# A change to a kernel

A Trainium2 kernel in raw Bass. Each change is traced through the code before it is run; then its result is given, and at the end why.

## The inputs

From the reference program:

~~~python
D_MODEL = 1024
BATCH = 1
SEQ = 512
DEPTH = 1
HEAD_DIM = 64
A_Q_HEADS = 6
A_KV_HEADS = 2
A_GROUPS = A_Q_HEADS // A_KV_HEADS
B_Q_HEADS = 6
B_KV_HEADS = 2
B_GROUPS = B_Q_HEADS // B_KV_HEADS
M_HEADS = 4
N_MEM = 256
GRID_W = 64
Q_BLOCK = 128
WINDOW = 128
ROPE_THETA = 10000.0
N_BRANCHES = 3
N_EXPERTS = 32
TOP_K = 4
D_EXPERT = D_MODEL
SWIGLU_ALPHA = 1.702
SWIGLU_LIMIT = 7.0
MOE_BLOCK = 128
EPS = 1e-6
A_Q = A_Q_HEADS * HEAD_DIM
A_KV = A_KV_HEADS * HEAD_DIM
B_Q = B_Q_HEADS * HEAD_DIM
B_KV = B_KV_HEADS * HEAD_DIM
M_Q = M_HEADS * HEAD_DIM
GATE_W = N_BRANCHES * D_MODEL
IN_WIDTH = A_Q + 2 * A_KV + B_Q + 2 * B_KV + M_Q + GATE_W
kernel_name = "hybrid_gated_gqa_window_memory_moe_encoder"
_drawn_inputs = setup_inputs
def setup_inputs(seed: int = 0) -> dict:
    key = jax.random.key(seed)
    ks = jax.random.split(key, 24)
    f32 = jnp.float32
    w = lambda k, shape, fan_in: jax.random.normal(k, shape, f32) * fan_in ** -0.5
    gain = lambda k, shape: 1.0 + 0.02 * jax.random.normal(k, shape, f32)
    small = lambda k, shape, sc: sc * jax.random.normal(k, shape, f32)
    L = DEPTH
    return {
        "x": jax.random.normal(ks[0], (BATCH, SEQ, D_MODEL), f32),
        "mem": jax.random.normal(ks[1], (BATCH, N_MEM, D_MODEL), f32),
        "norm_mix": gain(ks[2], (L, D_MODEL)),
        "w_in": w(ks[3], (L, D_MODEL, IN_WIDTH), D_MODEL),
        "q_norm_a": gain(ks[4], (L, HEAD_DIM)),
        "k_norm_a": gain(ks[5], (L, HEAD_DIM)),
        "sink_b": small(ks[6], (L, B_Q_HEADS), 0.5),
        "norm_mem": gain(ks[7], (L, D_MODEL)),
        "w_mem_kv": w(ks[8], (L, D_MODEL, 2 * M_Q), D_MODEL),
        "w_branch_a": w(ks[9], (L, A_Q, D_MODEL), A_Q),
        "w_branch_b": w(ks[10], (L, B_Q, D_MODEL), B_Q),
        "w_branch_m": w(ks[11], (L, M_Q, D_MODEL), M_Q),
        "w_out": w(ks[12], (L, D_MODEL, D_MODEL), D_MODEL),
        "norm_ffn": gain(ks[13], (L, D_MODEL)),
        "w_router": w(ks[14], (L, D_MODEL, N_EXPERTS), D_MODEL),
        "b_router": small(ks[15], (L, N_EXPERTS), 0.01),
        "w_gate_up": w(ks[16], (L, N_EXPERTS, D_MODEL, 2 * D_EXPERT), D_MODEL),
        "b_gate_up": small(ks[17], (L, N_EXPERTS, 2 * D_EXPERT), 0.02),
        "w_down": w(ks[18], (L, N_EXPERTS, D_EXPERT, D_MODEL), D_EXPERT),
        "b_down": small(ks[19], (L, N_EXPERTS, D_MODEL), 0.02),
        "norm_final": gain(ks[20], (D_MODEL,)),
    }
def setup_inputs(seed=0):
    import zlib
    import numpy as np
    out = dict(_drawn_inputs(seed))
    spreads = {}
    factors = {'norm_mix': 3.018,
     'q_norm_a': 6.422,
     'k_norm_a': 7.023,
     'sink_b': 61.576,
     'norm_mem': 5.471,
     'b_gate_up': 18.361,
     'b_down': 21.312,
     'norm_final': 8.678,
     'norm_ffn': 4.428,
     'b_router': 6.634}
    for name, (base, spread) in spreads.items():
        noise = np.random.default_rng([zlib.crc32(name.encode()), seed]).standard_normal(out[name].shape)
        drawn = base * np.exp(spread * noise) if base else spread * noise
        out[name] = __import__('jax').numpy.asarray(drawn.astype(out[name].dtype))
    for name, factor in factors.items():
        out[name] = (out[name] * factor).astype(out[name].dtype)
    return out
~~~

## The kernel

This version passes the check below. Parts that the changes do not touch are left out, as marked.

~~~python
from contextlib import ExitStack
import numpy as np
import concourse.bass as bass
from concourse import mybir
ALU = mybir.AluOpType
ACT = mybir.ActivationFunctionType
AX_X = mybir.AxisListType.X
F32 = mybir.dt.float32
F32R = mybir.dt.float32r
BF16 = mybir.dt.bfloat16
I32 = mybir.dt.int32
U32 = mybir.dt.uint32
P = 128
D = 1024
SEQ = 512
TB = SEQ // P
KD = D // P
N_MEM = 256
MB = N_MEM // P
HD = 64
N_Q = 6
GROUPS = 3
M_HEADS = 4
GRID_W = 64
EPS = 1e-6
SCALE = HD ** -0.5
MASKED = -1e30
N_EXP = 32
# ... lines 29 to 33 left out
NJ = MAX_JOBS + MAX_JOBS % 2 + 1
QA, KA, VA = 0, 384, 512
QB, KB, VB = 640, 1024, 1152
QM, GATES = 1280, 1536
COLS = 512
# ... lines 39 to 41 left out
def constants():
# ... lines 43 to 54 left out
    cols = np.zeros((P, 8), np.float32)
# ... lines 56 to 61 left out
    before = (p[:, None] < p[None, :]).astype(np.float32)
    counter = np.broadcast_to(p[None, :].astype(np.float32), (P, P))
    mask_prev = np.where(p[None, :] >= p[:, None], 0.0, MASKED)
    mask_next = np.where(p[None, :] <= p[:, None], 0.0, MASKED)
    fixed = np.concatenate([np.eye(P), counter, cols, before, mask_prev, mask_next], 1)
    return np.ascontiguousarray(fixed.astype(np.float32)), np.ascontiguousarray(rope.astype(np.float32))
class Tally:
    def __init__(self, eng, sem, start=0):
        self.eng, self.sem, self.n = eng, sem, start
# ... lines 71 to 73 left out
    def link(self, ins):
        self.inc(ins)
        self.eng.wait_ge(self.sem, self.n)
def encoder_kernel(nc, x, mem, norm_mix, w_in, q_norm_a, k_norm_a, sink_b, norm_mem, w_mem_kv,
# ... lines 78 to 80 left out
    with ctx:
        KIB = 1024
        base = -(-nc.sbuf_base // 32) * 32
        ctx.enter_context(nc.sbuf_tensor("whole_sbuf", [P, (nc.sbuf_usable_end - base - 64) // 4], F32))
        def sb(name, shape, dt, at):
            return nc.alloc_sbuf_tensor_at(name, shape, dt, offset=base + at)
        def sem(name):
            return ctx.enter_context(nc.semaphore(name))
        wh = [sb(f"w_high{i}", [P, UNIT], F32R, at) for i, at in enumerate((0, 16 * KIB, 128 * KIB))]
        wl = [sb(f"w_low{i}", [P, UNIT], F32R, at) for i, at in enumerate((32 * KIB, 48 * KIB, 144 * KIB))]
# ... lines 91 to 98 stand in the diff
        y_hi = sb("y_hi", [P, KD, SEQ], F32R, 96 * KIB)
        y_lo = sb("y_lo", [P, KD, SEQ], F32R, 112 * KIB)
        h_hi = sb("h_hi", [P, KD, SEQ], F32R, 128 * KIB)
        h_lo = sb("h_lo", [P, KD, SEQ], F32R, 144 * KIB)
        mem_hi = sb("mem_hi", [P, KD, N_MEM], F32R, 160 * KIB)
        mem_lo = sb("mem_lo", [P, KD, N_MEM], F32R, 168 * KIB)
        y_t = sb("y_t", [P, KD, SEQ], F32, 160 * KIB)
        kv_mem = sb("kv_mem", [P, MB, COLS], F32, 166 * KIB)
        merged = sb("merged", [P, TB, D], F32, 160 * KIB)
# ... lines 108 to 119 left out
        gate_sb = sb("gate_sb", [P, TB, COLS], F32, 176 * KIB)
        gated = sb("gated", [P, 2, COLS], F32, 184 * KIB)
        x2 = sb("x2", [P, TB, D], F32, 176 * KIB)
        ffn_gain = sb("ffn_gain", [P, D], F32, 192 * KIB)
        at = 198 * KIB
        def small(name, shape, dt):
            nonlocal at
            t = sb(name, shape, dt, at)
            size = int(np.prod(shape[1:])) * (2 if dt == BF16 else 4)
# ... lines 129 to 134 stand in the diff
        row_ms = small("row_ms", [P, 8], F32)
        row_rt = small("row_rt", [P, 8], F32)
        row_rstd = small("row_rstd", [P, 8], F32)
# ... lines 138 to 147 left out
        ident = sb("ident", [P, P], F32, 206 * KIB)
        counter = sb("counter", [P, P], F32, 206 * KIB + 512)
        cols = sb("cols", [P, 8], F32, 206 * KIB + 1024)
# ... lines 151 to 156 left out
        before = small("before", [P, P], F32)
# ... lines 158 to 209 left out
        ps = ctx.enter_context(nc.psum_tensor("ps", [P, 8, 512], F32))
        h2_rows = nc.dram_tensor("h2_rows", (SEQ + SLOTS, D), F32).ap()
        x_rows = nc.dram_tensor("x_rows", (SEQ + SLOTS, D), F32).ap()
        x_in = [sem(f"x_in{t}") for t in range(TB)]
        mem_in = sem("mem_in")
        const_in = sem("const_in")
        gains_in = sem("gains_in")
        rope_in = sem("rope_in")
        rope_b_in = sem("rope_b_in")
# ... lines 219 to 224 stand in the diff
        ones_ready = sem("ones_ready")
        pool_chain = sem("pool_chain")
        dve_chain = sem("dve_chain")
# ... lines 228 to 234 stand in the diff
        wh_done = sem("wh_done")
        wl_done = sem("wl_done")
        wl_pool = sem("wl_pool")
        gemm_ps = sem("gemm_ps")
        proj_done = sem("proj_done")
# ... lines 240 to 256 left out
        gate_done = sem("gate_done")
        gated_done = sem("gated_done")
        merge_done = sem("merge_done")
        mt_ps = sem("mt_ps")
        m_hi_done = sem("m_hi_done")
        m_lo_done = sem("m_lo_done")
# ... lines 263 to 312 left out
        w_in_k = w_in[0].rearrange("(k p) n -> p k n", p=P)
        w_kv_k = w_mem_kv[0].rearrange("(k p) n -> p k n", p=P)
# ... lines 315 to 335 stand in the diff
                return [(r, w_out_k[:, :, (u - 16) * COLS:(u - 15) * COLS])]
            half, branch = (u - 4) // 2 // 3, (u - 4) // 2 % 3
            if u % 2 == 0:
                c = GATES + branch * D + half * COLS
                return [(r, w_in_k[:, :, c:c + COLS])]
            n = slice(half * COLS, (half + 1) * COLS)
# ... lines 342 to 346 left out
        BANK = [0 if u == 3 else 4 * (u % 2) for u in range(18)]
# ... lines 348 to 350 left out
        for n in UNIT_TB:
            GEMMS.append(GEMMS[-1] + n)
        RAW_BASE, loads = [], [0, 0]
        for u in range(UNITS):
            loads[u % 2] += 16 * len(unit_parts(u))
            RAW_BASE.append(loads[u % 2])
        def halves(u):
# ... lines 358 to 371 stand in the diff
        HEADS = [("a", GROUPS * g + j, g, j) for g in range(2) for j in range(GROUPS)]
        HEADS += [("m", m // 2 + GROUPS * (m % 2), m % 2, 6 + m // 2) for m in range(M_HEADS)]
        HEADS += [("b", GROUPS * g + j, g, GROUPS + j) for g in range(2) for j in range(GROUPS)]
        NH = len(HEADS)
        FIRST = {n: "amb".index(HEADS[n][0]) for n in range(NH) if n == 0 or HEADS[n][0] != HEADS[n - 1][0]}
        FIRST_B = M_HEADS + N_Q
        WIDTH = {"m": N_MEM, "a": SEQ, "b": 3 * P}
        PAIRS = (GROUPS, M_HEADS // 2, GROUPS)
# ... lines 380 to 382 left out
        def window(qb):
            lo, hi = max(qb - 1, 0), min(qb + 2, TB)
# ... lines 385 to 406 left out
        def wait_low(eng, i, m):
            for parts, done, start in ((POOL_PARTS, wl_pool, 0), (DVE_PARTS, wl_done, W1)):
                if m % PARTS in parts:
                    eng.wait_ge(done, i * (2 * len(parts)) + (start + m // PARTS * len(parts) + parts.index(m % PARTS) + 1))
# ... lines 411 to 413 left out
        block = ctx.enter_context(nc.Block())
        @block.sync
# ... lines 416 to 430 stand in the diff
            sp.dma_start(rope_sb[:].rearrange("p a t d -> p (a t d)"), rope[:, 0:W_ROPE // 2]).then_inc(rope_in, 16)
            for h in range(8):
                gain = q_norm_a if h < N_Q else k_norm_a
                sp.dma_start(head_gain[:, h, :], gain.to_broadcast([P, HD])).then_inc(rope_in, 16)
            sp.dma_start(sinks[:], sink_b.to_broadcast([P, N_Q])).then_inc(rope_in, 16)
            for u in range(2, UNITS):
                load_unit(u)
                if u == 5:
                    sp.wait_ge(gemm_ps, GEMMS[4])
                    sp.dma_start(rope_b[:].rearrange("p a t d -> p (a t d)"), rope[:, W_ROPE // 2:]).then_inc(rope_b_in, 16)
            sp.wait_ge(y_ps, NH)
            sp.dma_start(ffn_gain[:], norm_ffn.to_broadcast([P, D])).then_inc(router_in, 16)
            sp.wait_ge(gemm_ps, GEMMS[16])
            sp.dma_start(router_w[:], w_router[0].rearrange("(k p) e -> p k e", p=P)).then_inc(router_in, 16)
            sp.dma_start(router_b[:], b_router[0].rearrange("(e a) -> e a", a=1)).then_inc(router_in, 16)
            sp.dma_start(before[:], fixed[:, 2 * P + 8:3 * P + 8]).then_inc(router_in, 16)
# ... lines 447 to 482 left out
            sp.dma_start(final_gain[:], norm_final.rearrange("(a n) -> a n", a=1).to_broadcast([P, D])).then_inc(fgain_in, 16)
            for t in range(TB):
                sp.wait_ge(out_ready, t + 1)
                sp.dma_start(out[0, t * P:(t + 1) * P, :], xf[:, t, :]).then_inc(out_done, 16)
# ... lines 487 to 529 stand in the diff
                for j in range(PAIRS[b]):
                    act.wait_ge(qk_ps, PREP_BANKS[b] + j + 1)
                    nc.scalar.activation(q_t[0:HD, j, :], ps[0:HD, 4 + j, :], ACT.Copy).then_inc(qk_low, 1)
                act.wait_ge(qk_ps, PREP_BANKS[b + 1])
                nc.scalar.activation(k_t[:], ps[:, 4 + PAIRS[b], :], ACT.Copy).then_inc(qk_low, 1)
            def exps(n):
                kind = HEADS[n][0]
                w = WIDTH[kind]
                for half in range(2):
                    act.wait_ge(max_ready, 2 * n + half + 1)
                    for qb in range(2 * half, 2 * half + 2):
                        if n:
                            act.wait_ge(pt_ps, TB * (n - 1) + qb + 1)
                        nc.scalar.activation(probs[:, qb, 0:w], ps[:, qb, 0:w], ACT.Exp, bias=neg_max[:, n % 2, qb:qb + 1],
                                             scale=SCALE, accum_out=row_sum[:, n % 2, qb:qb + 1]).then_inc(exp_done, 1)
# ... lines 545 to 548 left out
            def take_probs_t(n):
# ... lines 550 to 552 left out
                for qb in range(TB):
                    act.wait_ge(pt_ps, TB * n + qb + 1)
                    lo, hi = window(qb)[:2] if kind == "b" else (0, WIDTH[kind] // P)
                    nc.scalar.activation(probs_t[:, lo:hi, qb * P:(qb + 1) * P],
                                         ps[:, 4 + qb % 2, 0:(hi - lo) * P].rearrange("p (c q) -> p c q", q=P),
                                         ACT.Copy).then_inc(pt_done, 1)
            def take_y(n):
                half, chunk = HEADS[n][2:]
                act.wait_ge(y_ps, n + 1)
                nc.scalar.activation(y_t[HD * half:HD * (half + 1), chunk, :], ps[HD * half:HD * (half + 1), 6 + n % 2, :],
                                     ACT.Copy).then_inc(y_done, 1)
# ... lines 564 to 570 stand in the diff
                if n + 1 in FIRST:
                    take_y(n)
                    act.wait_ge(score_ps, TB * (n + 1))
# ... lines 574 to 576 left out
                    exps(n + 1)
                    take_y(n)
                else:
# ... lines 580 to 597 stand in the diff
                    act.wait_ge(sq2_done, t)
                nc.scalar.activation(ps[:, 2:4, :], x2[:, t, :].rearrange("p (a n) -> p a n", a=2), ACT.Square,
                                     accum_out=row_ss[:, t:t + 1]).then_inc(sq2_done, 1)
                act.wait_ge(ms2_ready, t + 1)
                nc.scalar.activation(row_rt[:, t:t + 1], row_ms[:, t:t + 1], ACT.Sqrt).then_inc(rt2_ready, 1)
            for t in range(TB):
# ... lines 604 to 606 left out
                nc.scalar.activation(h2_t[:, 0:4, :], ps[:, 0, :].rearrange("p (k m) -> p k m", k=4),
                                     ACT.Copy).then_inc(h2t_a, 1)
            for t in range(TB):
                act.wait_ge(top_ready, t + 1)
                nc.scalar.activation(top_e[:, t, :], top_v[:, t, 0:TOP_K], ACT.Exp, bias=top_neg[:, t:t + 1],
                                     accum_out=top_sum[:, t:t + 1]).then_inc(top_exp, 1)
# ... lines 613 to 628 left out
            with act.Fori(0, n_pairs) as i:
                for b in range(2):
# ... lines 631 to 647 left out
                    for n in range(2):
                        nc.scalar.activation(y_sb[:, n * COLS:(n + 1) * COLS], ps[:, 4 + n, :], ACT.Copy,
                                             scale=slot_gate[:, b:b + 1]).then_inc(y_ready, 1)
# ... lines 651 to 657 left out
        def _(pool):
# ... lines 659 to 699 left out
            with pool.Fori(0, n_pairs) as i:
                for b in range(2):
# ... lines 702 to 712 left out
                    nc.gpsimd.indirect_dma_start(out=x_rows, out_offset=bass.IndirectOffsetOnAxis(ap=slot_row[:, b:b + 1], axis=0),
                                                 in_=y_sb[:], in_offset=None, compute_op=ALU.add).then_inc(added, 16)
            pool.wait_ge(added, n_pairs * 32 + 16)
            for s in range(2):
                pool.wait_ge(xg_in[s], n_pairs * 16 + 16 * (1 - s))
# ... lines 718 to 754 stand in the diff
                step.inc(nc.vector.tensor_tensor(heads[t], heads[t],
                                                 head_ss[:, 8 * t:8 * t + 8].rearrange("p (h a) -> p h a", a=1).to_broadcast([P, 8, HD]), ALU.mult))
            dve.wait_ge(dve_chain, step.n)
            for t in range(TB):
                step.inc(nc.vector.tensor_tensor(heads[t], heads[t], head_gain[:], ALU.mult))
# ... lines 760 to 796 left out
            def normalise(n, half):
# ... lines 798 to 805 left out
                for qb in range(2 * half, 2 * half + 2):
                    p = probs[:, qb, 0:WIDTH[kind]]
                    nc.vector.tensor_scalar(p, p, row_inv[:, n % 2, qb:qb + 1], None, ALU.mult).then_inc(probs_ready, 1)
            dve.wait_ge(q_zero, 1)
            for n in range(NH):
# ... lines 811 to 818 left out
                if n < TB:
                    dve.wait_ge(proj_done, 3 * TB)
                    if n == 0:
                        dve.wait_ge(rope_b_in, 16)
                    rotate(n, QB, rope_b, rope_b_cos, rope_b_sin, 1)
# ... lines 824 to 832 stand in the diff
                    m = merged[:, t, half * COLS:(half + 1) * COLS]
                    if branch == 0:
                        nc.vector.tensor_tensor(m, ps[:, 4 + t, :], gate_sb[:, t, :], ALU.mult).then_inc(gated_done, 1)
                        continue
                    adds = TB * (2 * half + branch - 1) + t
                    if adds:
                        dve.wait_ge(merge_done, adds)
# ... lines 840 to 849 stand in the diff
                    dve.wait_ge(gemm_ps, GEMMS[16 + n] + t + 1)
                    v = x2[:, t, n * COLS:(n + 1) * COLS]
                    nc.vector.tensor_tensor(v, v, ps[:, 4 * n + t, :], ALU.add).then_inc(x2_done, 1)
# ... lines 853 to 855 left out
                    nc.vector.tensor_scalar(row_ms[:, t:t + 1], row_ss[:, t:t + 1], 1.0 / D, EPS, ALU.mult, ALU.add).then_inc(ms2_ready, 1)
# ... lines 857 to 860 left out
                    nc.vector.scalar_tensor_tensor(out=h2[:, t, :], in0=x2[:, t, :], scalar=row_rstd[:, t:t + 1], in1=ffn_gain[:],
                                                   op0=ALU.mult, op1=ALU.mult).then_inc(h2_done, 1)
            for t in range(TB):
# ... lines 864 to 868 left out
                nc.vector.tensor_scalar(logits_t[:, t, :], ps[0:N_EXP, 4 + t, 0:P], router_b[:, 0:1], None, ALU.add).then_inc(lt_sb, 1)
                dve.wait_ge(lg_ps, t + 1)
                step.link(nc.vector.tensor_copy(logits[:, t, :], ps[:, 4 + t, P:P + N_EXP]))
                step.link(nc.vector.max(top_v[:, t, :], logits[:, t, :]))
                step.inc(nc.vector.max_index(top_i[:, t, :], top_v[:, t, :], logits[:, t, :]))
                nc.vector.tensor_scalar(top_neg[:, t:t + 1], top_v[:, t, 0:1], -1.0, None, ALU.mult).then_inc(top_ready, 1)
            dve.wait_ge(dve_chain, step.n)
            step.link(nc.vector.tensor_copy(top_if[:], top_i[:]))
            step.inc(nc.vector.memset(chosen_sum[:, 0, :], 0.0))
            experts = counter[:, 0:N_EXP].rearrange("p (e k) -> p e k", k=1).to_broadcast([P, N_EXP, TOP_K])
            for t in range(TB):
                step.inc(nc.vector.tensor_tensor(one_hot[:, t, :, :], experts,
                                                 top_if[:, t:t + 1, 0:TOP_K].to_broadcast([P, N_EXP, TOP_K]), ALU.is_equal))
            dve.wait_ge(dve_chain, step.n)
            step.link(nc.vector.tensor_reduce(chosen[:].rearrange("p t e -> p (t e)"), one_hot[:].rearrange("p t e k -> p (t e) k"), AX_X, ALU.add))
            for t in range(TB):
                ins = nc.vector.tensor_tensor(chosen_sum[:, t + 1, :], chosen_sum[:, t, :], chosen[:, t, :], ALU.add)
                if t == TB - 1:
                    ins.then_inc(chosen_ready, 1)
# ... lines 888 to 1006 left out
            for t in range(TB):
                dve.wait_ge(fsq_done, t + 1)
                nc.vector.tensor_scalar(f_ms[:, t:t + 1], f_ss[:, t:t + 1], 1.0 / D, EPS, ALU.mult, ALU.add).then_inc(fms_ready, 1)
                dve.wait_ge(frt_ready, t + 1)
                step.link(nc.vector.reciprocal(f_rstd[:, t:t + 1], f_rt[:, t:t + 1]))
                nc.vector.scalar_tensor_tensor(out=xf[:, t, :], in0=xf[:, t, :], scalar=f_rstd[:, t:t + 1], in1=final_gain[:],
                                               op0=ALU.mult, op1=ALU.mult).then_inc(out_ready, 1)
        @block.tensor
        def _(pe):
            def three(bank, hi, lo, w_hi, w_lo, start, stop):
# ... lines 1017 to 1047 stand in the diff
                if k % 2:
                    last.then_inc(tr_ps, 1)
            gemm(1, h_hi, h_lo, lambda t: pe.wait_ge(h_lo_done, KD + t + 1))
            gemm(2, h_hi, h_lo, lambda t: pe.wait_ge(proj_done, t + 1))
            def prepare(n):
                b = FIRST[n]
                if n == 0:
                    pe.wait_ge(proj_done, 2 * TB)
# ... lines 1056 to 1061 left out
                for j in range(PAIRS[b]):
                    for t in range(TB):
                        last = turn(4 + j, t * P, proj[:, t, q0 + j * P:q0 + (j + 1) * P])
                    last.then_inc(qk_ps, 1)
                for c in range(4):
                    src = kv_mem[:, c % 2, (c // 2) * P:(c // 2 + 1) * P] if k0 is None else proj[:, c, k0:k0 + P]
                    last = turn(4 + PAIRS[b], c * P, src)
                last.then_inc(qk_ps, 1)
            def scores(n, qb):
# ... lines 1071 to 1082 left out
                if kind == "b":
                    lo, hi, off = window(qb)
# ... lines 1085 to 1088 left out
                    last = nc.tensor.matmul(ps[:, qb, 2 * P:3 * P], ident_b[:], band[:, 1 if qb < TB - 1 else 2, :],
                                            start=False, stop=True, skip_group_check=True)
                else:
                    keys = k_t[:, (chunk - 6) * N_MEM:(chunk - 5) * N_MEM] if kind == "m" else k_t[:]
                    last = nc.tensor.matmul(ps[:, qb, 0:WIDTH[kind]], q_b, keys, start=True, stop=True)
                last.then_inc(score_ps, 1)
            def turn_probs(n, qb):
# ... lines 1096 to 1099 left out
                lo, hi, off = window(qb) if kind == "b" else (0, WIDTH[kind] // P, 0)
                for c in range(hi - lo):
                    last = turn(4 + qb % 2, c * P, probs[:, qb, (off + c) * P:(off + c + 1) * P])
                last.then_inc(pt_ps, 1)
            def times_v(n):
# ... lines 1105 to 1112 left out
                for qb in range(TB):
                    pe.wait_ge(pt_done, TB * n + qb + 1)
                    lo, hi = window(qb)[:2] if kind == "b" else (0, len(v))
                    for c in range(lo, hi):
                        last = nc.tensor.matmul(ps[:, 6 + n % 2, qb * P:(qb + 1) * P], v[c], probs_t[:, c, qb * P:(qb + 1) * P],
                                                start=c == lo, stop=c == hi - 1)
                last.then_inc(y_ps, 1)
            prepare(0)
            gemm(3, mem_hi, mem_lo, lambda t: pe.wait_ge(proj_done, 2 * TB + t + 1))
            for qb in range(TB):
                scores(0, qb)
            for n in range(NH):
# ... lines 1125 to 1127 left out
                    turn_probs(n, qb)
                times_v(n)
                if n + 1 in FIRST:
# ... lines 1131 to 1136 stand in the diff
                        pe.wait_ge(exp_done, TB * NH)
                    else:
                        pe.wait_ge(gate_done, TB * (i - 1) + t + 1)
                def branch_bank(t):
                    if i == 0:
                        pe.wait_ge(y_lo_done, 1)
# ... lines 1143 to 1161 stand in the diff
                    pe.wait_ge(h2t_a, t)
                    pe.wait_ge(h2t_d, t)
                for k in range(KD):
                    last = turn(k // 4, (k % 4) * P, h2[:, t, k * P:(k + 1) * P])
                last.then_inc(h2t_ps, 1)
                pe.wait_ge(h2t_a, t + 1)
                pe.wait_ge(h2t_d, t + 1)
                for k in range(KD):
                    last = nc.tensor.matmul(ps[0:N_EXP, 4 + t, 0:P], router_w[:, k, :], h2_t[:, k, :], start=k == 0, stop=k == KD - 1)
                last.then_inc(lt_ps, 1)
                pe.wait_ge(lt_sb, t + 1)
                turn(4 + t, P, logits_t[:, t, :]).then_inc(lg_ps, 1)
# ... lines 1174 to 1184 left out
            for t in range(TB):
                last = turn(4, t * P, route_gate[:, t, :])
# ... lines 1187 to 1190 left out
            for t in range(TB):
                nc.tensor.matmul(ps[:, 5, t * 64:t * 64 + NJ], place_t[:, t, :], job_hot[0:N_EXP, :], start=True, stop=True)
                last = nc.tensor.matmul(ps[:, 6, t * 64:t * 64 + NJ], gate_t[:, t, :], job_hot[0:N_EXP, :], start=True, stop=True)
            last.then_inc(jobs_ps, 1)
            def slots(n):
                pe.wait_ge(slot_hot_ready, n + 1)
                for t in range(TB):
                    last = nc.tensor.matmul(ps[:, 7, 0:4], slot_hot[:, t, :], slot_rhs[:, t, :], start=t == 0, stop=t == TB - 1)
                last.then_inc(slot_ps, 1)
            def turn_tokens(s, h):
                for k in range(4):
                    last = turn(7 - h, k * P, xg[s][:, (4 * h + k) * P:(4 * h + k + 1) * P])
# ... lines 1203 to 1260 left out
def kernel(**inputs):
# ... lines 1262 to 1264 left out
    fixed, rope = constants()
    arrays, args = {}, []
    for name, a in [(n, inputs[n]) for n in _INS] + [("fixed", fixed), ("rope", rope)]:
        a = np.ascontiguousarray(a)
        arrays[f"in_{name}"] = a
        args.append(nc.dram_tensor(f"in_{name}", a.shape, mybir.dt.from_np(a.dtype), kind="ExternalInput").ap())
# ... lines 1271 to 1274 left out
~~~

## The check

Each version is built for the chip and then run in the instruction-level simulator with its race detector on. The run must end, and the outputs must be finite and agree with the reference within bounds. A version can fail by a data race, a semaphore race, a deadlock, NaN or inf, wrong values, a read of memory that it has not written, or a refusal by the build. The simulator fills memory that was never written with NaN and refuses most reads of bytes that still belong to an earlier tile.

## Change 1, to the kernel above

~~~diff
--- before.py
+++ after.py
@@ -91,8 +91,8 @@
         raw = [sb(f"w_raw{i}", [P, UNIT], F32, (64 + 16 * i) * KIB) for i in range(4)]
         x_sb = sb("x_sb", [P, TB, D], F32, 96 * KIB)
         mem_sb = sb("mem_sb", [P, MB, D], F32, 112 * KIB)
-        mix_gain = sb("mix_gain", [P, D], F32, 120 * KIB)
-        mem_gain = sb("mem_gain", [P, D], F32, 124 * KIB)
+        x_squares = sb("x_squares", [P, TB, D], F32, 160 * KIB)
+        mem_squares = sb("mem_squares", [P, MB, D], F32, 120 * KIB)
         proj = sb("proj", [P, TB, GATES], F32, 96 * KIB)
         squares = sb("squares", [P, TB, COLS], F32, 120 * KIB)
         probs = sb("probs", [P, TB, COLS], F32, 120 * KIB)
@@ -129,6 +129,8 @@
             at += -(-size // 32) * 32
             return t
         band = small("band", [P, 3, P], BF16)
+        gain_rows = small("gain_rows", [2 * KD, P], F32)
+        gains = small("gains", [P, 2 * KD], F32)
         sinks = small("sinks", [P, N_Q], F32)
         sinks8 = small("sinks8", [P, N_Q, TB], F32)
         row_ss = small("row_ss", [P, 8], F32)
@@ -219,6 +221,7 @@
         band_in = sem("band_in")
         bias_in = sem("bias_in")
         raw_in = [sem(f"raw_in{i}") for i in range(2)]
+        first_in = sem("first_in")
         part_in = [sem(f"part_in{i}") for i in range(8)]
         x2_in = sem("x2_in")
         router_in = sem("router_in")
@@ -228,7 +231,9 @@
         sq_done = sem("sq_done")
         ms_ready = sem("ms_ready")
         rt_ready = sem("rt_ready")
-        xs_ready = sem("xs_ready")
+        tr_ps_gain = sem("tr_ps_gain")
+        gains_ready = sem("gains_ready")
+        rstd_ready = sem("rstd_ready")
         tr_ps = sem("tr_ps")
         h_hi_done = sem("h_hi_done")
         h_lo_done = sem("h_lo_done")
@@ -315,21 +320,10 @@
         w_out_k = w_out[0].rearrange("(k p) n -> p k n", p=P)
         def kview(t, k, n):
             return t[:, 0:k * n].rearrange("p (k n) -> p k n", k=k)
-        def heads_split(dst, src, nk):
-            parts = []
-            for g in range(2):
-                for j in range(GROUPS):
-                    parts.append((dst[:, :, (2 * j + g) * HD:(2 * j + g + 1) * HD],
-                                  src[:, :, (GROUPS * g + j) * HD:(GROUPS * g + j + 1) * HD]))
-            return parts
         def unit_parts(u):
             r = kview(raw[u % 2], KD, COLS)
-            if u == 0:
-                return heads_split(r[:, :, 0:384], w_in_k[:, :, QA:KA], KD) + [(r[:, :, 384:512], w_in_k[:, :, KA:VA])]
-            if u == 1:
-                return [(r[:, :, 0:128], w_in_k[:, :, VA:QB])] + heads_split(r[:, :, 128:512], w_in_k[:, :, QB:KB], KD)
-            if u == 2:
-                return [(r, w_in_k[:, :, KB:GATES])]
+            if u < 3:
+                return [(r, w_in_k[:, :, u * COLS:(u + 1) * COLS])]
             if u == 3:
                 return [(r, w_kv_k)]
             if u >= 16:
@@ -358,14 +352,15 @@
             mid = (UNIT_K[u] + 1) // 2
             return ((0, mid), (mid, UNIT_K[u]))
         def split_high(act, u):
-            act.wait_ge(raw_in[u % 2], RAW_BASE[u])
             if u >= 2:
                 act.wait_ge(gemm_ps, GEMMS[u - 1])
             for a, b in halves(u):
+                act.wait_ge(*((first_in, 16) if u == a == 0 else (raw_in[u % 2], RAW_BASE[u])))
                 nc.scalar.activation(wh[u % 2][:, a * COLS:b * COLS], raw[u % 2][:, a * COLS:b * COLS],
                                      ACT.Copy).then_inc(wh_done, 1)
-        def split_low(dve, u):
-            for n, (a, b) in enumerate(halves(u)):
+        def split_low(dve, u, parts=(0, 1)):
+            for n in parts:
+                a, b = halves(u)[n]
                 dve.wait_ge(wh_done, 2 * u + n + 1)
                 nc.vector.tensor_tensor(wl[u % 2][:, a * COLS:b * COLS], raw[u % 2][:, a * COLS:b * COLS],
                                         wh[u % 2][:, a * COLS:b * COLS].bitcast(F32), ALU.subtract).then_inc(wl_done, 1)
@@ -416,15 +411,14 @@
         def _(sp):
             for t in range(TB):
                 sp.dma_start(x_sb[:, t, :], x[0, t * P:(t + 1) * P, :]).then_inc(x_in[t], 16)
-            sp.dma_start(ident[:], fixed[:, 0:P]).then_inc(const_in, 16)
-            sp.dma_start(counter[:], fixed[:, P:2 * P]).then_inc(const_in, 16)
-            sp.dma_start(cols[:], fixed[:, 2 * P:2 * P + 8]).then_inc(const_in, 16)
             def load_unit(u):
                 if u >= 2:
                     sp.wait_ge(wl_done, 2 * (u - 1))
                 for dst, src in unit_parts(u):
                     sp.dma_start(dst, src).then_inc(raw_in[u % 2], 16)
-            load_unit(0)
+            mid = KD // 2
+            sp.dma_start(kview(raw[0], KD, COLS)[:, 0:mid, :], w_in_k[:, 0:mid, 0:COLS]).then_inc(first_in, 16)
+            sp.dma_start(kview(raw[0], KD, COLS)[:, mid:, :], w_in_k[:, mid:, 0:COLS]).then_inc(raw_in[0], 16)
             load_unit(1)
             for t in range(MB):
                 sp.dma_start(mem_sb[:, t, :], mem[0, t * P:(t + 1) * P, :]).then_inc(mem_in, 16)
@@ -487,43 +481,51 @@
             sp.wait_ge(out_done, 16 * TB)
         @block.scalar
         def _(act):
-            act.dma_start(mix_gain[:], norm_mix.to_broadcast([P, D])).then_inc(gains_in, 16)
-            act.dma_start(mem_gain[:], norm_mem.to_broadcast([P, D])).then_inc(gains_in, 16)
-            for t in range(TB):
-                act.wait_ge(x_in[t], 16)
-                nc.scalar.activation(ps[:, 2 * t:2 * t + 2, :], x_sb[:, t, :].rearrange("p (a n) -> p a n", a=2), ACT.Square,
-                                     accum_out=row_ss[:, t:t + 1]).then_inc(sq_done, 1)
-            act.wait_ge(ms_ready, 1)
-            nc.scalar.activation(row_rt[:, 0:4], row_ms[:, 0:4], ACT.Sqrt).then_inc(rt_ready, 1)
+            act.dma_start(gain_rows[0:KD, :], norm_mix[0].rearrange("(k p) -> k p", p=P)).then_inc(gains_in, 16)
+            act.dma_start(gain_rows[KD:2 * KD, :], norm_mem[0].rearrange("(k p) -> k p", p=P)).then_inc(gains_in, 16)
+            act.dma_start(ident[:], fixed[:, 0:P]).then_inc(gains_in, 16)
+            act.dma_start(counter[:], fixed[:, P:2 * P]).then_inc(const_in, 16)
+            act.dma_start(cols[:], fixed[:, 2 * P:2 * P + 8]).then_inc(const_in, 16)
             for k in range(KD):
                 act.wait_ge(tr_ps, k + 1)
-                nc.scalar.activation(h_hi[:, k, :], ps[:, k % 4, :], ACT.Copy).then_inc(h_hi_done, 1)
+                nc.scalar.activation(h_hi[:, k, :], ps[:, k, :], ACT.Identity, scale=gains[:, k:k + 1]).then_inc(h_hi_done, 1)
             split_high(act, 0)
+            for t in range(TB):
+                act.wait_ge(x_in[t], 16)
+                nc.scalar.activation(x_squares[:, t, :], x_sb[:, t, :], ACT.Square, accum_out=row_ss[:, t:t + 1]).then_inc(sq_done, 1)
             split_high(act, 1)
             act.wait_ge(mem_in, 16 * MB)
             for t in range(MB):
-                act.wait_ge(sq_done, TB)
-                nc.scalar.activation(ps[:, 4 + 2 * t:6 + 2 * t, :], mem_sb[:, t, :].rearrange("p (a n) -> p a n", a=2),
-                                     ACT.Square, accum_out=row_ss[:, 4 + t:5 + t]).then_inc(sq_done, 1)
-            act.wait_ge(ms_ready, 2)
-            nc.scalar.activation(row_rt[:, 4:6], row_ms[:, 4:6], ACT.Sqrt).then_inc(rt_ready, 1)
-            def take_proj(u, dst):
+                nc.scalar.activation(mem_squares[:, t, :], mem_sb[:, t, :], ACT.Square,
+                                     accum_out=row_ss[:, 4 + t:5 + t]).then_inc(sq_done, 1)
+            act.wait_ge(ms_ready, 1)
+            nc.scalar.activation(row_rt[:, 0:6], row_ms[:, 0:6], ACT.Sqrt).then_inc(rt_ready, 1)
+            act.wait_ge(rstd_ready, 1)
+            def take_proj(u, pieces, row=0):
                 for t in range(UNIT_TB[u]):
                     if u == 0 and t == 2:
                         act.wait_ge(tr_ps, KD + 4)
                     act.wait_ge(gemm_ps, GEMMS[u] + t + 1)
-                    nc.scalar.activation(dst(t), ps[:, BANK[u] + t, :], ACT.Copy).then_inc(proj_done, 1)
-            take_proj(0, lambda t: proj[:, t, 0:COLS])
+                    for dst, a, b in pieces(t):
+                        src, n = ps[:, BANK[u] + t, a:b], b - a
+                        if n == N_Q * HD:
+                            dst = dst.rearrange("p (j g d) -> p g j d", g=2, d=HD)
+                            src = src.rearrange("p (g j d) -> p g j d", g=2, d=HD)
+                        ins = nc.scalar.activation(dst, src, ACT.Copy, scale=row_rstd[:, row + t:row + t + 1])
+                    ins.then_inc(proj_done, 1)
+            take_proj(0, lambda t: [(proj[:, t, QA:KA], 0, 384), (proj[:, t, KA:VA], 384, 512)])
             for q in range(KD // 2):
                 act.wait_ge(tr_ps, KD + q + 1)
-                nc.scalar.activation(mem_hi[:, 2 * q:2 * q + 2, :], ps[:, 4 + q, :].rearrange("p (k m) -> p k m", k=2),
-                                     ACT.Copy).then_inc(h_hi_done, 1)
+                for k in (2 * q, 2 * q + 1):
+                    ins = nc.scalar.activation(mem_hi[:, k, :], ps[:, 4 + q, (k % 2) * N_MEM:(k % 2 + 1) * N_MEM], ACT.Identity,
+                                               scale=gains[:, KD + k:KD + k + 1])
+                ins.then_inc(h_hi_done, 1)
             split_high(act, 2)
-            act.wait_ge(ms_ready, 3)
+            act.wait_ge(ms_ready, 2)
             nc.scalar.activation(head_rt[:], head_ss[:], ACT.Sqrt).then_inc(rt_ready, 1)
-            take_proj(1, lambda t: proj[:, t, COLS:2 * COLS])
+            take_proj(1, lambda t: [(proj[:, t, VA:QB], 0, 128), (proj[:, t, QB:KB], 128, 512)])
             split_high(act, 3)
-            take_proj(2, lambda t: proj[:, t, 2 * COLS:3 * COLS])
+            take_proj(2, lambda t: [(proj[:, t, 2 * COLS:3 * COLS], 0, COLS)])
             split_high(act, 4)
             split_high(act, 5)
             def prepare(b):
@@ -564,7 +566,7 @@
             act.wait_ge(q_zero, 1)
             prepare(0)
             act.wait_ge(gemm_ps, GEMMS[4])
-            take_proj(3, lambda t: kv_mem[:, t, :])
+            take_proj(3, lambda t: [(kv_mem[:, t, :], 0, COLS)], row=TB)
             exps(0)
             for n in range(NH):
                 take_probs_t(n)
@@ -580,18 +582,22 @@
                     take_y(n)
             act.wait_ge(y_done, NH)
             nc.scalar.activation(y_hi[:], y_t[:], ACT.Copy).then_inc(y_hi_done, 1)
+            def take_merged(ks):
+                for k in ks:
+                    act.wait_ge(mt_ps, k + 1)
+                    nc.scalar.activation(h_hi[:, k, :], ps[:, k, :], ACT.Copy).then_inc(m_hi_done, 1)
             for i in range(6):
                 g = 4 + 2 * i
                 for t in range(TB):
                     act.wait_ge(gemm_ps, GEMMS[g] + t + 1)
                     if i:
                         act.wait_ge(gated_done, TB * (i - 1) + t + 1)
-                    nc.scalar.activation(gate_sb[:, t, :], ps[:, t, :], ACT.Sigmoid).then_inc(gate_done, 1)
+                    nc.scalar.activation(gate_sb[:, t, :], ps[:, t, :], ACT.Sigmoid, scale=row_rstd[:, t:t + 1]).then_inc(gate_done, 1)
+                if i == 5:
+                    take_merged(range(KD // 2))
                 split_high(act, g + 2)
                 split_high(act, g + 3)
-            for k in range(KD):
-                act.wait_ge(mt_ps, k + 1)
-                nc.scalar.activation(h_hi[:, k, :], ps[:, k, :], ACT.Copy).then_inc(m_hi_done, 1)
+            take_merged(range(KD // 2, KD))
             for t in range(TB):
                 act.wait_ge(x2_done, TB + t + 1)
                 if t:
@@ -718,37 +724,33 @@
         @block.vector
         def _(dve):
             step = Tally(dve, dve_chain)
-            dve.wait_ge(sq_done, TB)
-            nc.vector.tensor_scalar(row_ms[:, 0:4], row_ss[:, 0:4], 1.0 / D, EPS, ALU.mult, ALU.add).then_inc(ms_ready, 1)
-            dve.wait_ge(rt_ready, 1)
-            step.link(nc.vector.reciprocal(row_rstd[:, 0:4], row_rt[:, 0:4]))
-            dve.wait_ge(gains_in, 32)
-            for t in range(TB):
-                nc.vector.scalar_tensor_tensor(out=x_sb[:, t, :], in0=x_sb[:, t, :], scalar=row_rstd[:, t:t + 1], in1=mix_gain[:],
-                                               op0=ALU.mult, op1=ALU.mult).then_inc(xs_ready, 1)
+            dve.wait_ge(tr_ps_gain, 1)
+            nc.vector.tensor_copy(gains[:], ps[:, 0, 0:2 * KD]).then_inc(gains_ready, 1)
+            dve.wait_ge(gains_ready, 1)
             for k in range(KD):
                 dve.wait_ge(h_hi_done, k + 1)
-                nc.vector.tensor_tensor(h_lo[:, k, :], ps[:, k % 4, :], h_hi[:, k, :].bitcast(F32), ALU.subtract).then_inc(h_lo_done, 1)
+                nc.vector.scalar_tensor_tensor(out=h_lo[:, k, :], in0=ps[:, k, :], scalar=gains[:, k:k + 1],
+                                               in1=h_hi[:, k, :].bitcast(F32), op0=ALU.mult, op1=ALU.subtract).then_inc(h_lo_done, 1)
             split_low(dve, 0)
             split_low(dve, 1)
             dve.wait_ge(sq_done, TB + MB)
-            nc.vector.tensor_scalar(row_ms[:, 4:6], row_ss[:, 4:6], 1.0 / D, EPS, ALU.mult, ALU.add).then_inc(ms_ready, 1)
-            dve.wait_ge(rt_ready, 2)
-            step.link(nc.vector.reciprocal(row_rstd[:, 4:6], row_rt[:, 4:6]))
-            for t in range(MB):
-                nc.vector.scalar_tensor_tensor(out=mem_sb[:, t, :], in0=mem_sb[:, t, :], scalar=row_rstd[:, 4 + t:5 + t], in1=mem_gain[:],
-                                               op0=ALU.mult, op1=ALU.mult).then_inc(xs_ready, 1)
+            nc.vector.tensor_scalar(row_ms[:, 0:6], row_ss[:, 0:6], 1.0 / D, EPS, ALU.mult, ALU.add).then_inc(ms_ready, 1)
+            dve.wait_ge(rt_ready, 1)
+            nc.vector.reciprocal(row_rstd[:, 0:6], row_rt[:, 0:6]).then_inc(rstd_ready, 1)
             for q in range(KD // 2):
                 dve.wait_ge(h_hi_done, KD + q + 1)
-                nc.vector.tensor_tensor(mem_lo[:, 2 * q:2 * q + 2, :], ps[:, 4 + q, :].rearrange("p (k m) -> p k m", k=2),
-                                        mem_hi[:, 2 * q:2 * q + 2, :].bitcast(F32), ALU.subtract).then_inc(h_lo_done, 1)
+                for k in (2 * q, 2 * q + 1):
+                    ins = nc.vector.scalar_tensor_tensor(out=mem_lo[:, k, :], in0=ps[:, 4 + q, (k % 2) * N_MEM:(k % 2 + 1) * N_MEM],
+                                                         scalar=gains[:, KD + k:KD + k + 1], in1=mem_hi[:, k, :].bitcast(F32),
+                                                         op0=ALU.mult, op1=ALU.subtract)
+                ins.then_inc(h_lo_done, 1)
             split_low(dve, 2)
             dve.wait_ge(rope_in, 16 * 10)
             dve.wait_ge(proj_done, TB)
             step.link(nc.vector.tensor_tensor(squares[:], proj[:, :, 0:COLS], proj[:, :, 0:COLS], ALU.mult))
             step.link(nc.vector.tensor_reduce(head_ss[:], squares[:].rearrange("p t (h d) -> p (t h) d", d=HD), AX_X, ALU.add))
             nc.vector.tensor_scalar(head_ss[:], head_ss[:], 1.0 / HD, EPS, ALU.mult, ALU.add).then_inc(ms_ready, 1)
-            dve.wait_ge(rt_ready, 3)
+            dve.wait_ge(rt_ready, 2)
             step.link(nc.vector.reciprocal(head_ss[:], head_rt[:]))
             heads = [proj[:, t, 0:COLS].rearrange("p (h d) -> p h d", d=HD) for t in range(TB)]
             for t in range(TB):
@@ -824,9 +826,17 @@
             dve.wait_ge(y_hi_done, 1)
             nc.vector.tensor_tensor(y_lo[:], y_t[:], y_hi[:].bitcast(F32), ALU.subtract).then_inc(y_lo_done, 1)
             dve.wait_ge(y_lo_done, 1)
+            def take_merged(ks):
+                for k in ks:
+                    dve.wait_ge(m_hi_done, k + 1)
+                    nc.vector.tensor_tensor(h_lo[:, k, :], ps[:, k, :], h_hi[:, k, :].bitcast(F32), ALU.subtract).then_inc(m_lo_done, 1)
             for i in range(6):
                 half, branch = i // 3, i % 3
-                split_low(dve, 6 + 2 * i)
+                if i == 5:
+                    take_merged(range(KD // 2))
+                    split_low(dve, 16, (0,))
+                else:
+                    split_low(dve, 6 + 2 * i)
                 for t in range(TB):
                     dve.wait_ge(gemm_ps, GEMMS[5 + 2 * i] + t + 1)
                     dve.wait_ge(gate_done, TB * i + t + 1)
@@ -840,10 +850,10 @@
                     nc.vector.tensor_tensor(gated[:, t % 2, :], ps[:, 4 + t, :], gate_sb[:, t, :], ALU.mult).then_inc(gated_done, 1)
                     dve.wait_ge(gated_done, TB * i + t + 1)
                     nc.vector.tensor_tensor(m, m, gated[:, t % 2, :], ALU.add).then_inc(merge_done, 1)
+                if i == 5:
+                    split_low(dve, 16, (1,))
                 split_low(dve, 7 + 2 * i)
-            for k in range(KD):
-                dve.wait_ge(m_hi_done, k + 1)
-                nc.vector.tensor_tensor(h_lo[:, k, :], ps[:, k, :], h_hi[:, k, :].bitcast(F32), ALU.subtract).then_inc(m_lo_done, 1)
+            take_merged(range(KD // 2, KD))
             dve.wait_ge(x2_in, 16 * TB)
             for n in range(2):
                 for t in range(TB):
@@ -1017,31 +1027,34 @@
                 nc.tensor.matmul(bank, hi, w_hi, start=start, stop=False)
                 nc.tensor.matmul(bank, hi, w_lo, start=False, stop=False)
                 return nc.tensor.matmul(bank, lo, w_hi, start=False, stop=stop)
-            def gemm(u, hi, lo, free):
+            def gemm(u, hi, lo, free, ks=None):
                 n_k = UNIT_K[u]
+                ks = ks or range(n_k)
                 mid = halves(u)[0][1]
                 h_w, l_w = kview(wh[u % 2], n_k, COLS), kview(wl[u % 2], n_k, COLS)
                 for t in range(UNIT_TB[u]):
                     free(t)
-                    for k in range(n_k):
+                    for k in ks:
                         if t == 0 and k in (0, mid):
                             pe.wait_ge(wl_done, 2 * u + (2 if k else 1))
                         m = slice(t * P, (t + 1) * P)
                         last = three(ps[:, BANK[u] + t, :], hi[:, k, m], lo[:, k, m], h_w[:, k, :], l_w[:, k, :], k == 0, k == n_k - 1)
-                    last.then_inc(gemm_ps, 1)
+                    if ks[-1] == n_k - 1:
+                        last.then_inc(gemm_ps, 1)
             def turn(bank, col, src):
                 n = src.shape[0]
                 return nc.tensor.transpose(ps[0:src.shape[1], bank, col:col + n], src, ident[0:n, 0:n])
-            pe.wait_ge(const_in, 48)
-            pe.wait_ge(xs_ready, TB)
-            for k in range(KD):
-                if k >= 4:
-                    pe.wait_ge(h_lo_done, k - 3)
-                for t in range(TB):
-                    last = turn(k % 4, t * P, x_sb[:, t, k * P:(k + 1) * P])
-                last.then_inc(tr_ps, 1)
+            pe.wait_ge(gains_in, 48)
+            turn(0, 0, gain_rows[:]).then_inc(tr_ps_gain, 1)
+            pe.wait_ge(gains_ready, 1)
+            for t in range(TB):
+                pe.wait_ge(x_in[t], 16)
+                for k in range(KD):
+                    last = turn(k, t * P, x_sb[:, t, k * P:(k + 1) * P])
+                    if t == TB - 1:
+                        last.then_inc(tr_ps, 1)
             gemm(0, h_hi, h_lo, lambda t: pe.wait_ge(h_lo_done, KD))
-            pe.wait_ge(xs_ready, TB + MB)
+            pe.wait_ge(mem_in, 16 * MB)
             for k in range(KD):
                 for t in range(MB):
                     last = turn(4 + k // 2, (k % 2) * N_MEM + t * P, mem_sb[:, t, k * P:(k + 1) * P])
@@ -1131,6 +1144,14 @@
                     prepare(n + 1)
                     for qb in range(TB):
                         scores(n + 1, qb)
+            def turn_merged(ks, free):
+                if ks[0]:
+                    pe.wait_ge(merge_done, 4 * TB)
+                for k in ks:
+                    free(k)
+                    for t in range(TB):
+                        last = turn(k, t * P, merged[:, t, k * P:(k + 1) * P])
+                    last.then_inc(mt_ps, 1)
             for i in range(6):
                 def gate_bank(t):
                     if i == 0:
@@ -1143,19 +1164,16 @@
                     else:
                         pe.wait_ge(gated_done, TB * (i - 1) + t + 1)
                 gemm(4 + 2 * i, h_hi, h_lo, gate_bank)
+                if i == 5:
+                    pe.wait_ge(merge_done, 2 * TB)
+                    turn_merged(range(KD // 2), lambda k: pe.wait_ge(gate_done, 5 * TB + k + 1))
                 k0 = (0, 3, 6)[i % 3]
                 gemm(5 + 2 * i, y_hi[:, k0:, :], y_lo[:, k0:, :], branch_bank)
-            for k in range(KD):
-                if k == 0:
-                    pe.wait_ge(merge_done, 2 * TB)
-                    pe.wait_ge(gate_done, 6 * TB)
-                if k == 4:
-                    pe.wait_ge(merge_done, 4 * TB)
-                for t in range(TB):
-                    last = turn(k, t * P, merged[:, t, k * P:(k + 1) * P])
-                last.then_inc(mt_ps, 1)
-            for u in (16, 17):
-                gemm(u, h_hi, h_lo, lambda t: pe.wait_ge(m_lo_done, KD))
+            mid = KD // 2
+            gemm(16, h_hi, h_lo, lambda t: pe.wait_ge(m_lo_done, mid), range(mid))
+            turn_merged(range(mid, KD), lambda k: None)
+            gemm(16, h_hi, h_lo, lambda t: pe.wait_ge(m_lo_done, KD), range(mid, KD))
+            gemm(17, h_hi, h_lo, lambda t: None)
             for t in range(TB):
                 pe.wait_ge(h2_done, t + 1)
                 if t:
~~~

### Trace

1. Hunks in order.
 - Gain broadcasts go; `x_squares` (160-176 KiB) and `mem_squares` (120-128 KiB) come.
 - `gain_rows` [16, 128] and `gains` [128, 16] join the small area.
 - Semaphores `first_in`, `tr_ps_gain`, `gains_ready`, `rstd_ready` replace `xs_ready`.
 - `heads_split` goes; in `unit_parts`, units 0-2 now have one plain part each.
 - `split_high` waits per half; `split_low` takes `parts`.
 - `ident`, `counter` and `cols` loads move from SP to ACT: `ident` on `gains_in`, the others on `const_in`. Unit 0 is loaded in halves.
 - ACT: gain is applied when banks 0-7 are evacuated, rstd at `take_proj` and at the Sigmoid; the head permutation moves there too.
 - ACT, DVE, PE: the first half of the merged transpose moves beside branch gemm 15, and gemm 16 is split over k.
 - DVE: `gains` copy, one rstd for six columns, `scalar_tensor_tensor` for the low parts.
 - PE: `gemm` gains `ks`; its first wait is `gains_in` 48 instead of `const_in` 48.

2. Space. `gain_rows` adds 512 bytes and `gains` 64. The small area starts at 198 KiB and `ident` sits at 206 KiB; many entries between are left out, so no total can be formed and nothing rests on it.

3. Gains path. `norm_mix[0].rearrange("(k p) -> k p", p=P)` gives [8, 128]; the two DMAs fill rows 0-7 and 8-15. With `ident` that is 3 × 16 = 48, the full count PE waits for. `turn(0, 0, gain_rows[:])` writes `ps[0:128, 0, 0:16]`. DVE copies it after `tr_ps_gain` 1, then waits on `gains_ready` before using `gains` as a scalar. PE waits on `gains_ready` before overwriting bank 0. ACT's read of `gains` follows `tr_ps`, which follows PE's wait. Ordered.

4. First transposes. The loop is t outer, k inner; `tr_ps` is incremented only at t = 3, so value k+1 means bank k is complete for all four t. ACT takes bank k, and DVE takes it after `h_hi_done` k+1. Gemm 0 (banks 0-3) and the mem transposes (4-7) come after `h_lo_done` 8, so no bank is rewritten early.

5. Unit 0 load. `halves(0)` is (0,4), (4,8). `u == a == 0` selects `first_in` 16 for the first half; the second waits `raw_in[0]` at `RAW_BASE[0]` = 16, now that the unit has one part. One DMA supplies each. Unit 2 brings `raw_in[0]` to 32. No intermediate count is relied on.

6. Do the squares overwrite live data? `x_squares` shares 160-176 KiB with `mem_hi` and `mem_lo`. DVE waits `sq_done` 6 before any `mem_lo` write, and ACT waits `ms_ready` 1, which follows that, before `mem_hi`. `squares` at 120 KiB is likewise written by DVE after `sq_done` 6. `proj` t = 3 starts at 96+18 = 114 KiB, inside `mem_sb`; the wait `tr_ps` 12 at t = 2 covers PE's reads, and ACT's own square reads completed before `rstd_ready`.

7. Arithmetic. A per-row rstd commutes with the gemm, so scaling its output is correct; mem uses columns 4 and 5 through `row=TB`. Head order: the old destination slot 2j+g took source 3g+j. The new `"(j g d) -> g j d"` against `"(g j d) -> g j d"` gives the same map. Unit 1 columns split at 128, matching VA and QB. The Sigmoid scale applies rstd before the function, as required.

8. Counts. Three `ms_ready`/`rt_ready` stages become two, and the head stage waits for 2 on both. `mem_hi` and `mem_lo` increment once per q on the second instruction; ACT and DVE are strict FIFO by the Trainium skill's TensorE page. Gemm 1's wait `KD + t + 1` still fits.

9. Late overlap, i = 5. PE runs gemm 14, then waits `merge_done` 8 (half 0 complete) and `gate_done` 20+k+1 before writing bank k. ACT writes `h_hi` 0-3 only after all four results of gemm 14, its last reader. Gemm 15 needs unit 15's low parts, split at i = 4, and writes banks 4-7. ACT's `split_high(16)` needs no gemm after gemm 14; DVE's first half of split 16 then proceeds. No cycle appears.

10. Gemm 16 with `range(4)` waits `m_lo_done` 4 and `wl_done` 33, starting groups in banks 0-3. `turn_merged(4..7)` waits `merge_done` 16 and touches banks 4-7 only, so the open groups keep their bits. The second half waits `m_lo_done` 8 and `wl_done` 34, stops at k = 7 and only then increments `gemm_ps`. Gemm 17 in banks 4-7 follows that `m_lo_done` 8 wait, and its unit is split before DVE's last `take_merged`. This closes.

11. Removed waits. PE's `pe.wait_ge(const_in, 48)` covered `ident`, `counter` and `cols`. Its replacement `pe.wait_ge(gains_in, 48)` covers the gains and `ident`. What now orders `counter`? It is written by `act.dma_start(counter[:], ...).then_inc(const_in, 16)` and read by DVE in `experts = counter[:, 0:N_EXP]...` for `one_hot`. DVE's printed waits before it (`gains_ready`, `h_hi_done`, `sq_done`, `gemm_ps`, `lg_ps` and others) lead to instructions of PE, ACT, SP, GpSimd and DVE itself, none of which waits on `const_in` in the printed code. ACT issuing the DMA is not completion: the Trainium skill's DMA page says only the full completion count shows that data landed, and placing DMAs on the same queue is no substitute for that wait. A completed `gains_in` says nothing about `counter`.

12. Could an unprinted line wait on `const_in`? The diff changes none besides PE's. The semaphore formerly reached 48 over three DMAs and now, by the printed lines, reaches 32. An untouched wait for 48 would hang. An untouched wait for 32 would be sound now, but would formerly have been only a partial count. Readers of `cols` lie in left-out parts and cannot be judged. On the printed lines, the `counter` write and read are simply unordered.

13. Weighing. The buffer reuse, bank reuse, split accumulation and head order all close. The open fault is `counter`, and probably `cols`, whose DMA completion lost its only printed wait. In time the data would land long before use, so values would likely be right, but a race detector should report the unordered DMA write and DVE read. A data race is the forecast; a left-out wait for 48, giving a hang, is the second possibility.

Verdict before the run: it fails with a data race (chance of passing: 30 in 100).

### Result

The version failed with a data race.

~~~text
RaceCondition: Single-core race (core 0)
READ(counter_110) without proper synchronization with prior op WRITE(counter_110) that updates const_in to 16, but this READ only waited on const_in >= 0. The prior op is SDMA packets on HWDGE queue of Activation (qActDynamicHW) engines 0,1,2,3,4,5,6,7,8,9,10,11,12,13,14,15 (#3 on engine 0).
Prior Instruction I-646 : ACT DMACopy out=[dt.float32@counter_110_set:[[128, 128], [1, 128]]] in=[dt.float32@in_fixed_set+128:[[648, 128], [1, 128]]] queue=qActDynamicHW mode=Copy oob_is_err=True cce_op=AluOpType.bypass single_packet=False ant_dge_precooked=True  update:S[const_in]+=16
Current Instruction I-2493 : DVE TensorTensor out=[dt.float32@one_hot_126_set:[[512, 128], [1, 128]]] in=[dt.float32@counter_110_set:[[128, 128], [1, 32], [0, 4]], dt.float32@top_if_121_set:[[32, 128], [0, 32], [1, 4]]] op=AluOpType.is_equal  update:S[dve_chain]++1
~~~

## Trying a fix

Step 11 found it: the WRITE is ACT's `counter` load (I-646, `const_in` to 16), the READ the DVE `one_hot` comparison (I-2493), with `const_in >= 0`. PE needs a wait for the full 32, beside its `mem_in` wait, which also covers `cols` for readers ordered behind PE.

~~~diff
--- before.py
+++ after.py
@@ -1056,4 +1056,5 @@
             gemm(0, h_hi, h_lo, lambda t: pe.wait_ge(h_lo_done, KD))
             pe.wait_ge(mem_in, 16 * MB)
+            pe.wait_ge(const_in, 32)
             for k in range(KD):
                 for t in range(MB):
~~~

The `counter` and `cols` loads bring `const_in` to exactly 32, so the wait ends and counts both in full. DVE waits for `lg_ps`, incremented by later PE transposes, before it reads `counter`, so the order reaches it. The first transposes still start on `gains_in` alone. The risks are a left-out reader of `cols` not ordered behind PE, or a later fault that this race hid; both seem less likely than a pass. Chance of passing: 85 in 100.

The patched version passed the check.

The run confirms that a full `const_in` wait on PE orders the `counter` read; the patched version was not run on a chip. The patch cures the fault. Of the first transposes, only that of `gain_rows` starts on `gains_in` alone; those of `x_sb` also wait for `gains_ready` and `x_in`. The patch also holds PE's mem transposes behind both loads, an overlap that the change had allowed. A wait for 32 on DVE before `experts` would order the printed read of `counter` without that. Which left-out lines read `cols` remains unseen.

## Why change 1 failed

Before the change, PE's `pe.wait_ge(const_in, 48)` stood ahead of its first transpose, and every DVE step fed by PE inherited that order. The deciding rule is on the Trainium skill's DMA page: only the full completion count shows that data has landed.

On a chip the order is missing too. The copy is issued at the start and read after most of the attention and router work, so stale data is unlikely. Chip behaviour: not run.

The trace in hindsight. The forecast was right. Step 11 decided it, and it holds: it listed what the removed `const_in` wait had covered and reached the reader of `counter`.

Step 12 and the second possibility in step 13 rested on left-out lines. The patched version settles the wait for 48: its `const_in` still totals 32, so such an unseen wait would have hung it, and none exists. Step 13's "and probably `cols`" was a guess. The message names only `counter`; the patched version's wait for 32 counts both loads, and its run reported no unordered read of `cols`. Step 2 left the space total open; the version built.

To carry over. When constant loads that share a semaphore are split or moved and the wait on it is replaced, list every buffer that the old wait covered, and check that each one's later readers, on every engine, are still ordered behind a wait for its full DMA count, either directly or through another engine.
